# A change to a kernel

A Trainium2 kernel in raw Bass. Each change is traced through the code before it is run; then its result is given, and at the end why.

## The inputs

From the reference program:

~~~python
D_MODEL = 1024
BATCH = 1
SEQ = 512
DEPTH = 1
GRID_W = 64
HEAD_DIM_A = 128
N_Q_HEADS_A = 8
N_KV_HEADS_A = 2
ROPE_THETA = 10000.0
Q_BLOCK = 128
HEAD_DIM_B = 64
N_HEADS_PER_DIL = 4
DIL_PAIRS = ((128, 1), (512, 4), (2048, 16))
N_HEADS_B = N_HEADS_PER_DIL * len(DIL_PAIRS)
BAND_BLOCK = 64
N_REL_BUCKETS = 32
REL_MAX_DIST = 1024
D_FF = 4 * D_MODEL
D_PLE = 256
NORM_EPS = 1e-6
NEG_INF = -1e30
SPLIT_SIZES = (
    N_Q_HEADS_A * HEAD_DIM_A,
    N_KV_HEADS_A * HEAD_DIM_A,
    N_KV_HEADS_A * HEAD_DIM_A,
    N_HEADS_B * HEAD_DIM_B,
    N_HEADS_B * HEAD_DIM_B,
    N_HEADS_B * HEAD_DIM_B,
    D_MODEL,
    D_MODEL,
)
D_IN_PROJ = sum(SPLIT_SIZES)
MEM_LEN = 256
RET_HEADS = 4
RET_HEAD_DIM = 128
RET_WIDTH = RET_HEADS * RET_HEAD_DIM
DIFF_HEADS = 4
DIFF_HALF_DIM = 64
DIFF_V_DIM = 2 * DIFF_HALF_DIM
DIFF_WIDTH = DIFF_HEADS * DIFF_V_DIM
MIX_WIDTH = RET_WIDTH + DIFF_WIDTH
IN_COLS = 4 * RET_WIDTH + 3 * DIFF_WIDTH
MEM_HEADS = 4
D_FF_2 = 2816
EPS = 1e-6
def setup_inputs(seed=0):
    out = dict(first_inputs(seed))
    for name, value in second_inputs(seed + 1).items():
        if name != "x":
            out[name + "_2"] = value
    return out
def setup_inputs(seed=0):
    import zlib
    import numpy as np
    out = dict(_drawn_inputs(seed))
    spreads = {}
    factors = {'norm_mix_g': 6.079,
     'b_gate': 8.0,
     'q_norm_g': 8.0,
     'k_norm_g': 8.0,
     'norm_ple_g': 7.14,
     'norm_ffn1_2': 5.686,
     'ret_norm_2': 8.0,
     'diff_q_norm_2': 8.0,
     'diff_k_norm_2': 8.0,
     'diff_norm_2': 8.0,
     'norm_mem_q_2': 8.0,
     'norm_mem_kv_2': 8.0,
     'mem_q_norm_2': 8.0,
     'mem_k_norm_2': 8.0,
     'norm_ffn2_2': 8.0,
     'norm_out_2': 2.88}
    for name, (base, spread) in spreads.items():
        noise = np.random.default_rng([zlib.crc32(name.encode()), seed]).standard_normal(out[name].shape)
        drawn = base * np.exp(spread * noise) if base else spread * noise
        out[name] = __import__('jax').numpy.asarray(drawn.astype(out[name].dtype))
    for name, factor in factors.items():
        out[name] = (out[name] * factor).astype(out[name].dtype)
    return out
~~~

## The kernel

This version passes the check below. Parts that the changes do not touch are left out, as marked.

~~~python
import math
from contextlib import ExitStack
import numpy as np
import concourse.bass as bass
import concourse.mybir as mybir
from concourse.alu_op_type import AluOpType as ALU
F32 = mybir.dt.float32
R32 = mybir.dt.float32r
I32 = mybir.dt.int32
ACT = mybir.ActivationFunctionType
AX = mybir.AxisListType
P = 128
S = 512
D = 1024
KT = D // P
# ... lines 16 to 19 left out
G_MIX, G_MLP, G_PLE, G_FIN, G_F1, G_MX2, G_MQ, G_MKV, G_F2, G_OUT = (8 * i for i in range(10))
# ... lines 21 to 71 left out
class Signals:
# ... lines 73 to 80 left out
    def up(self, name, *key, by=1):
        n = self.count[name] = self.count.get(name, 0) + by
        self.values[name, key] = n
        return self.sem(name), by
    def at(self, name, *key):
        if not self.known:
            return self.sem(name), 0
        return self.sem(name), self.values[name, key]
    def now(self, name):
        return self.sem(name), self.count.get(name, 0)
class Fresh:
# ... lines 92 to 101 left out
class Quiet:
    def then_inc(self, sem, by):
        return self
    def wait_ge(self, sem, value):
        return self
# ... lines 107 to 123 left out
class Operand:
    def __init__(self, hi, lo, hi_made, lo_made):
        self.hi, self.lo, self.hi_made, self.lo_made = hi, lo, hi_made, lo_made
class Job:
# ... lines 128 to 131 left out
class Block:
# ... lines 133 to 136 left out
class Cycle:
# ... lines 138 to 160 left out
class Kernel:
    def __init__(self, nc, stack, io):
        self.nc, self.stack, self.io, self.names = nc, stack, io, 0
        self.sig = Signals(lambda name: stack.enter_context(nc.semaphore(name)))
        self.up, self.at = self.sig.up, self.sig.at
# ... lines 166 to 173 left out
        self.turns, self.before, self.place_of = {}, {}, self.place_of if known else {}
# ... lines 175 to 200 left out
    def bank(self, name):
        banks = self.place_of[name][0]
        if len(banks) == 1:
            return self.ps[:, banks[0], :]
        return self.ps[:, banks[0]:banks[0] + 2, :].rearrange("p b n -> p (b n)")[:, 0:768]
    def full(self, name):
        return self.sig.sem(f"full{self.place_of[name][0][0]}"), 1
    def filled(self, name):
        if not self.sig.known:
            return self.sig.sem("full0"), 0
        return self.sig.sem(f"full{self.place_of[name][0][0]}"), self.place_of[name][1]
    def drained(self, name):
        return self.sig.sem(f"free{self.place_of[name][0][0]}"), 1
# ... lines 214 to 217 left out
    def memory(self):
        sb, pa, nc = self.sb, self.pa, self.nc
        self.XGh, self.XGl = sb(0, [P, KT, S], R32), sb(16, [P, KT, S], R32)
# ... lines 221 to 226 left out
        self.G = sb(81, [P, N_SMALL])
        self.tiny_all, self.tiny_used = sb(82.5, [P, 1024]), 0
        self.RB, self.RBr, self.ACC = sb(86.5, [P, S]), sb(86.5, [P, S], R32), sb(88.5, [P, S])
        self.tmp = [sb(90.5 + 2 * i, [P, S])[:, :] for i in range(2)]
        self.tmp_r = [sb(90.5 + 2 * i, [P, S], R32)[:, :] for i in range(2)]
        self.X = sb(X_AT, [P, KT, S])
# ... lines 233 to 239 stand in the diff
        self.QA = [pa(kb, [P, 2, S], R32) for kb in (32, 36, 104)]
        self.PAs = [pa(kb, [P, S])[:, :] for kb in (40, 42, 108, 110)]
        self.PTA = (pa(44, [P, 4, S], R32), pa(52, [P, 4, S], R32))
        self.rope, self.rope_k = pa(60, [P, 2, S]), pa(72, [P, 2, S])
        self.qg = [pa(64 + 2 * i, [P, S])[:, :] for i in range(2)]
# ... lines 245 to 248 left out
        self.OA = Operand([pa(72 + 4 * i, [P, S], R32)[:, :] for i in range(8)],
# ... lines 250 to 258 left out
        self.OB = Operand([pa(77 + 2 * i, [P, S], R32)[:, :] for i in range(2)],
# ... lines 260 to 265 left out
        self.M = Operand([pa(32 + 2 * i, [P, S], R32)[:, :] for i in range(8)],
# ... lines 267 to 273 left out
        self.pT, self.YP = pa(78, [P, 2, S]), pa(86, [P, KT, S])
        self.po = Operand([pa(82 + 2 * i, [P, S], R32)[:, :] for i in range(2)],
                          [pa(102 + 2 * i, [P, S], R32)[:, :] for i in range(2)],
                          lambda k: self.at("po_hi", k), lambda k: self.at("po_lo", k))
        self.xg["ple"] = Operand(*self.H[0], *made("ple"))
# ... lines 279 to 284 left out
        self.MIX = Operand([pa(56 + 2 * i, [P, S], R32)[:, :] for i in range(8)],
# ... lines 286 to 288 left out
        self.OM = Operand(self.MIX.hi, self.MIX.lo, lambda k: self.at("om_hi", k), lambda k: self.cleared(("pv_m", k)))
# ... lines 290 to 293 left out
        at = [0, 512, 896, 1152]
# ... lines 295 to 297 left out
        self.memT = pa(102, [P, KT, 256])
        self.mraw = [pa(88 + 2 * i, [P, 2, 256])[:, :, :] for i in range(4)]
        self.mx = Operand([pa(k, [P, 256], R32)[:, :] for k in range(KT)], [pa(8 + k, [P, 256], R32)[:, :] for k in range(KT)],
                          lambda k: self.at("mx_hi", k), lambda k: self.at("mx_lo", k))
        self.memK = [pa(8 * i, [P, KT, 256], R32) for i in range(2)]
# ... lines 303 to 311 left out
        self.dots, self.lam_e, self.unused = tiny(2), tiny(2), tiny(1)
# ... lines 313 to 315 left out
        self.nm = {"mix": norm(16), "mlp": norm(4), "ple": norm(4), "both": norm(8)}
# ... lines 317 to 322 left out
        for v in ("mx2", "mq", "f2"):
# ... lines 324 to 343 left out
    def plan_first(self):
        w, xg, xc, cycle = self.io["w_in"], self.xg["mix"], self.xg["class"], self.cycle
        feat = self.feature_block
        early, j_a, j_oa, j_b = cycle(0, 1, 2, 3, 4, 5, 6), cycle(0, 1), cycle(0, 1, 3), cycle(1, 0)
        self.stage("ka", [feat(w, KA, "ka", xg, early, (0, 1), together=True)])
        self.stage("va", [Block([(w[:, VA:VA + 256], 0)], 8, 256,
                                [Job(("va", i), xg, 0, 256, early, tiles=(i, i + 1)) for i in (0, 2)])])
        qa = [feat(w, QA + P * j, "qa", xg, early if j == 0 else j_a, (j, j + 1)) for j in range(0, 8, 2)]
        ga = [feat(w, GA + P * j, "ga", xg, j_a, (j, j + 1)) for j in range(0, 8, 2)]
# ... lines 353 to 355 left out
        self.stage("oa", [feat(self.io["w_out_a"], P * j, "oa", self.OA, j_oa, (j, j + 1)) for j in range(0, 8, 2)])
# ... lines 357 to 377 left out
        self.stage("ob", [Block([(self.io["w_out_b"], 0)], 2, D, [Job(("ob", j), self.OB, P * j, P, j_o) for j in range(8)])])
        self.stage("out", [feat(self.io["w_out"], P * j, "out", self.M, j_o, (j, j + 1), together=j == 0) for j in range(0, 8, 2)])
        self.plan_ffn("ff", ["w_ff1"], "w_ff2", self.xg["mlp"])
        j_p = cycle(1, 2, 3, 4, 5, 6, 0)
        self.stage("ple", [Block([(self.io["w_ple"], 0)], 2, D, [Job(("ple", j), self.po, P * j, P, j_p) for j in range(8)])])
        self.stage("pg", [feat(self.io["w_ple_gate"], P * j, "pg", self.xg["ple"], j_p, (j, j + 1), together=j == 0)
                          for j in range(0, 8, 2)])
    def plan_ffn(self, name, ups, down, operand, last=False):
        w2, jc = self.io[down], self.cycle(0, 1, 2, 3, 4, 5, 6)
# ... lines 387 to 390 left out
        for g, (t0, n) in enumerate(groups):
            h = Operand(*self.H[g % 2], lambda k, g=g: self.at("h_hi", name, g, k), lambda k, g=g: self.at("h_lo", name, g, k))
            ups_of.append([Block([(self.io[w][:, P * t:P * t + 256], 0)], 8, 256,
# ... lines 394 to 412 left out
    def plan_second(self):
        w, xg, cycle, feat = self.io["w_in_2"], self.xg["mx2"], self.cycle, self.feature_block
        self.plan_ffn("ff1", ["ffn1_w1_2", "ffn1_w3_2"], "ffn1_w2_2", self.xg["both"])
        j2 = cycle(0, 1, 2)
        tok = lambda name, c: Block([(w[:, c:c + 256], 0)], 8, 256,
                                    [Job((*name, m), xg, 0, 256, j2, tiles=(2 * m, 2 * m + 1)) for m in range(2)],
# ... lines 419 to 422 left out
        root = lambda s, n, c: Block([(w[:, c:c + 256], 0)], 8, 256,
                                     [Job(("rqk", s, n, e), xg, P * e, P, j2) for e in range(2)])
        for s in range(2):
            self.stage(("ret", s), [tok(("rv", s), RV + 256 * s), root(s, 1, RK + 256 * s), root(s, 2, RQ + 256 * s)])
            if s == 0:
                self.stage("rg", [feat(w, RG + P * j, "rg", xg, j2, (j, j + 1)) for j in (0, 2)])
        wkv = self.io["mem_w_kv_2"]
# ... lines 430 to 434 left out
        self.stage("out2", [feat(self.io["w_out_2"], P * j, "out2", self.MIX, jo, (j, j + 1)) for j in range(0, 8, 2)])
        jm, jm2, jm3 = cycle(1, 6, 0), cycle(0, 1, 6, 7), cycle(0, 1, 2, 3, 4, 5, 6)
        self.stage("mq", [feat(self.io["mem_w_q_2"], 256 * h, "mq", self.xg["mq"], jm, (2 * h, 2 * h + 1), together=h == 0)
                          for h in range(4)])
        wo, b = self.io["mem_w_o_2"], self.start["mq"] + 4
# ... lines 440 to 445 left out
        self.plan_ffn("ff2", ["ffn2_w1_2", "ffn2_w3_2"], "ffn2_w2_2", self.xg["f2"], last=True)
# ... lines 447 to 513 left out
    def sp_weights(self, sp, new):
        for b, blk in enumerate(self.plan):
# ... lines 516 to 522 left out
            for ap, off in blk.strips:
                sp.dma_start(raw[:, :, off:off + ap.shape[1]], ap.rearrange("(k p) c -> p k c", p=P)).then_inc(
                    *self.up(f"w_in{b % 2}", b, by=16))
    def act_absorb(self, act, new, v, t, place, made, gain=None):
        yield place
        x, xg = self.X[:, t, :], self.xg[v]
        before = {"mix": [], "mlp": [self.filled(("gb", 7))], "ple": [self.filled(("ff", "dn", 2, 7))],
                  "both": [self.filled(("ff", "up", 0, 31))], "mx2": [self.filled(("ff1", "up", 1, 21))],
                  "mq": [self.filled(("rqk", 1, 2, 1))], "f2": [self.filled(("mq", 7))]}[v]
        for w in new(made, *before):
            act.wait_ge(*w)
        act.activation(xg.hi[t], x, ACT.Copy, scale=gain).then_inc(*self.up("xg_hi", v, t))
# ... lines 535 to 543 left out
    def dve_absorb(self, dve, new, v, t, place, made, gain):
        yield place
        xg = self.xg[v]
        for w in new(self.at("xg_hi", v, t), made):
            dve.wait_ge(*w)
        dve.scalar_tensor_tensor(out=xg.lo[t], in0=self.X[:, t, :], scalar=gain, in1=xg.hi[t].bitcast(F32),
# ... lines 550 to 557 left out
    def pe_norm(self, pe, new, v, place, heads=()):
# ... lines 559 to 562 left out
        for w in new(self.absorbed(v, KT - 1)):
# ... lines 564 to 611 left out
    def dve_rows(self, dve, new, rh, rl, r, rows, made, low_made, rows_before, place):
# ... lines 613 to 617 left out
        dve.tensor_tensor(by_token(rows), self.ident.unsqueeze(1).broadcast_to([P, 4, P]), spread4(rh),
                          ALU.mult).then_inc(*self.up(*made))
    def act_rows(self, act, new, rl, low_made, rows, made, rows_before, place):
# ... lines 621 to 625 left out
        done.then_inc(*self.up(*made))
# ... lines 627 to 688 left out
    def sp_begin(self, sp, new):
        yield -3.0
        io, up = self.io, self.up
        x = io["xT"].rearrange("(k p) s -> p k s", p=P)
        w0 = self.plan[0].strips[0][0].rearrange("(k p) c -> p k c", p=P)
        raw = self.RAW[0][:, :].rearrange("p (k c) -> p k c", k=8)
# ... lines 695 to 701 stand in the diff
        sp.dma_start(raw[:, 4:8, :], w0[:, 4:8, :]).then_inc(*up("first_w2", by=16))
        sp.dma_start(self.X[:, 4:6, :], x[:, 4:6, :]).then_inc(*up("x4", by=16))
        sp.dma_start(self.X[:, 6:8, :], x[:, 6:8, :]).then_inc(*up("x6", by=16))
        yield -0.9
        sp.dma_start(self.G[:, n:], io["smalls"][:, n:]).then_inc(*up("smalls", by=16))
        sp.dma_start(self.rope[:, :, :], io["rope"].rearrange("a p s -> p a s")).then_inc(*up("rope", by=16))
        sp.dma_start(self.cst[:, :], io["consts"]).then_inc(*up("consts", by=16))
        sp.dma_start(self.sel[:, :], io["selectors"]).then_inc(*up("selectors", by=16))
        sp.dma_start(self.rel[:, :], io["rel"]).then_inc(*up("rel", by=16))
    def x_loaded(self, t):
        return self.at(("x0", "x1", "x2", "x2", "x4", "x4", "x6", "x6")[t])
# ... lines 713 to 715 left out
    def pe_warm_up(self, pe, new):
        yield -3.0
        for w in new(self.at("zeros"), *self.claim(("warm",), 7)):
            pe.wait_ge(*w)
        for i in range(WARM):
            done = pe.matmul(self.bank(("warm",))[:, 0:P], self.RB[:, 0:P], self.RB[:, 0:P], start=True, stop=True)
# ... lines 722 to 742 stand in the diff
                act.wait_ge(*w)
            act.activation(self.tmp[t % 2], self.X[:, t, :], ACT.Square).then_inc(*self.up("x_sq", t))
        yield 0.4
        for w in new(self.at("consts")):
# ... lines 747 to 763 stand in the diff
                *self.up("xg_lo", "mix", t))
        yield 0.7
        for w in new(self.at("rope"), self.at("smalls")):
            dve.wait_ge(*w)
        for i in range(2):
            g = (G_KA, G_KS)[i]
            dve.tensor_scalar(self.rope_k[:, i, :], self.rope[:, i, :], self.G[:, g:g + 1], None, ALU.mult).then_inc(
                *self.up("rope_k", i))
        yield 1.35
        for i in range(2):
            g = (G_QA, G_QS)[i]
            dve.tensor_scalar(self.rope[:, i, :], self.rope[:, i, :], self.G[:, g:g + 1], None, ALU.mult).then_inc(
# ... lines 776 to 791 left out
    def pool_rotate(self, pool, new, n, rope, rope_made, place):
# ... lines 793 to 796 left out
        pool.tensor_tensor(qs, qs, rope[:, 1, :], ALU.mult).then_inc(*self.up("turned", n))
    def dve_rotate(self, dve, new, name, n, rope, rope_made, place):
# ... lines 799 to 804 left out
        for w in new(self.at("turned", n), self.cleared(name)):
# ... lines 806 to 826 left out
    def head_ev(self, n):
        return self.nm["mix" if n < 10 else "mq"]["ev"]
# ... lines 829 to 863 left out
    def act_values(self, act, new, name, r, r_made, before, place, parts):
# ... lines 865 to 867 left out
        for src, hi, lo, col, made in parts:
            act.activation(hi, self.bank(name)[:, src], ACT.Copy, scale=r[:, col:col + 1]).then_inc(*self.up("v_hi", *made))
    def dve_values(self, dve, new, name, r, place, parts):
        for n, (src, hi, lo, col, made) in enumerate(parts):
# ... lines 872 to 883 left out
        before = [self.filled(("head_sums", n - 2))] if j >= 2 else [self.at("x_acc", 7) if j == 0 else self.filled(("rows", "mix"))]
# ... lines 885 to 915 left out
    def pe_attend_a(self, pe, new, j):
        kv, q, s = j // 4, self.QA[j % 3], self.place_a(j)
        for at, what, i in sorted([(s + 0.14 * i, "score", i) for i in range(4)] + [(s + 0.14 * i + 0.41, "turn", i) for i in range(4)]):
# ... lines 919 to 926 left out
            else:
                n = 4 * j + i
                for w in new(self.at("probs", "a", n), self.at("consts"), *self.claim(("turn_a", j, i), (2, 5)[i % 2])):
                    pe.wait_ge(*w)
                out = self.bank(("turn_a", j, i))
# ... lines 932 to 938 stand in the diff
            pe.wait_ge(*w)
        out = self.bank(("pv_a", j))
        for c in range(4):
            vh, vl = (x[:, c, kv * P:(kv + 1) * P] for x in self.VA)
            pe.matmul(out, vh, hi[:, c, :], start=c == 0, stop=False)
            pe.matmul(out, vh, lo[:, c, :], start=False, stop=False)
            done = pe.matmul(out, vl, hi[:, c, :], start=False, stop=c == 3)
        done.then_inc(*self.full(("pv_a", j)))
# ... lines 947 to 953 stand in the diff
            if what == "low":
                for w in new(self.filled(("qk_a", j, i)), self.at("nrq", j) if j else self.at("first_nrq"), *([self.filled(("turn_a", j - 1, i))] if j else [])):
                    dve.wait_ge(*w)
                dve.tensor_scalar(p, self.bank(("qk_a", j, i)), nrq[:, i:i + 1], None, ALU.mult, ALU.min, accum_out=low).then_inc(
                    *self.drained(("qk_a", j, i)))
# ... lines 959 to 963 left out
                    dve.wait_ge(*w)
                dve.tensor_scalar(p, p, inv, None, ALU.mult).then_inc(*self.up("probs", "a", n))
            else:
                for w in new(self.at("pt_hi", "a", n)):
                    dve.wait_ge(*w)
# ... lines 969 to 975 stand in the diff
            *self.drained(("pv_a", j)))
    def act_attend_a(self, act, new, j):
        s = self.place_a(j)
        for at, what, i in sorted([(s + 0.14 * i + 0.12, "exp", i) for i in range(4)] + [(s + 0.14 * i + 0.47, "turned", i) for i in range(4)]):
            yield at
            n = 4 * j + i
            p, (low, total, inv) = self.PAs[n % 4], self.ua_n[n]
            if what == "exp":
                for w in new(self.cleared(("qk_a", j, i))):
                    act.wait_ge(*w)
                act.activation(p, p, ACT.Exp, bias=low, scale=-1.0, accum_out=total).then_inc(*self.up("exp", "a", n))
            else:
                for w in new(self.filled(("turn_a", j, i)), *([self.filled(("pv_a", j - 1))] if j else [])):
# ... lines 989 to 995 stand in the diff
        act.activation(self.OA.hi[j], self.bank(("pv_a", j)), ACT.Copy).then_inc(*self.up("oa_hi", j))
    def pe_bias_rows(self, pe, new):
        for n, c in enumerate(range(0, 9 * 256, 512)):
            yield 4.75 + 0.12 * n
            k = min(512, 9 * 256 - c)
# ... lines 1001 to 1025 left out
    def sp_bias_rows(self, sp, new):
# ... lines 1027 to 1029 left out
        sp.dma_start(self.bias_rows, self.bias_out[0:12, :]).then_inc(*self.up("bias_rows", by=16))
# ... lines 1031 to 1033 left out
        for h in range(4):
            for g, (s0, s1) in enumerate(((0, 7), (7, 8), (8, 9))):
                src = bass.AP(tensor=self.bias_rows.tensor, offset=((4 * g + h) * 9 + s0) * 256, ap=[[0, P], [1, 256 * (s1 - s0)]])
                sp.dma_start(self.tables[h, :, 256 * s0:256 * s1], src).then_inc(*self.up("bias_tables", by=16))
# ... lines 1038 to 1046 left out
    def act_sigmoids(self, act, new, name, dst, bias, places):
        for j in range(8):
# ... lines 1049 to 1051 left out
            act.activation(dst[:, j, :], dst[:, j, :], ACT.Sigmoid, bias=self.G[:, bias + j:bias + j + 1]).then_inc(
# ... lines 1053 to 1058 left out
    def dve_constants(self, dve, new):
        yield 5.05
        G = self.G
        for w in new(self.at("smalls"), self.filled(("sums", "mix"))):
            dve.wait_ge(*w)
        for k in range(2):
            c = G_LAM + 128 * k
            x = self.ACC[:, 64 * k:64 * k + 64]
            dve.tensor_tensor(x, G[:, c:c + 64], G[:, c + 64:c + 128], ALU.mult).then_inc(*self.up("vector"))
            for w in new(self.sig.now("vector")):
                dve.wait_ge(*w)
            dve.tensor_reduce(self.dots[:, k:k + 1], x, AX.X, ALU.add).then_inc(*self.up("dots", k))
        dve.tensor_tensor(self.GG, G[:, G_FIN:G_FIN + 8], G[:, G_F1:G_F1 + 8], ALU.mult)
        dve.tensor_tensor(self.g_dk, G[:, G_DQ:G_DQ + 1], G[:, G_DK:G_DK + 1], ALU.mult)
        dve.tensor_tensor(self.g_mk, G[:, G_MEMQ:G_MEMQ + 2], G[:, G_MEMK:G_MEMK + 2], ALU.mult)
        dve.tensor_scalar(self.g_do, G[:, G_DIF:G_DIF + 1], 1.0 - LAM_INIT, None, ALU.mult).then_inc(*self.up("constants"))
# ... lines 1075 to 1088 left out
    def act_remake(self, act, new):
        for t in range(KT):
# ... lines 1091 to 1093 left out
            act.activation(classed(self.xg["class"].hi[t]), classes(self.X[:, t, :]), ACT.Copy, scale=self.gain(G_MIX, t)).then_inc(
                *self.up("xg_hi", "class", t))
    def dve_remake(self, dve, new):
        for t in range(KT):
            yield self.remake_place(t) + 1.5 * US
            xg = self.xg["class"]
            for w in new(self.at("xg_hi", "class", t)):
                dve.wait_ge(*w)
            dve.scalar_tensor_tensor(out=classed(xg.lo[t]), in0=classes(self.X[:, t, :]), scalar=self.gain(G_MIX, t),
                                     in1=classed(xg.hi[t].bitcast(F32)), op0=ALU.mult, op1=ALU.subtract).then_inc(
                *self.up("xg_lo", "class", t))
# ... lines 1105 to 1110 left out
        before = [self.at("qkb_lo", u - 2)] if u >= 2 else [self.filled(("head_sums", 9 - u))]
# ... lines 1112 to 1119 left out
        hi, lo = (x[:, n, :] for x in self.QKB[pair])
# ... lines 1121 to 1168 left out
    def sp_biases(self, sp, new):
        for h in range(4):
# ... lines 1171 to 1175 left out
            sp.dma_start(self.bias[h % 2][:, :, :], src).then_inc(*self.up(f"bias{h % 2}", h, by=16))
# ... lines 1177 to 1184 left out
        hi, lo = self.QKB[pair]
# ... lines 1186 to 1242 left out
        hi, lo = self.PTB[u % 2]
# ... lines 1244 to 1280 left out
        before = [self.at("m_lo", j - 4)] if j >= 4 else [self.filled(("pv_b", 1, 7))]
# ... lines 1282 to 1299 left out
    def x_before(self, v, t):
        if v == "mix":
            return [self.at("xg_lo", "class", t), self.at("x_sq", t) if t else self.at("x_first")]
        return [self.at("xg_lo", v, t), self.at("sq", v, t) if t else self.at("acc_first", v)]
    def dve_residual(self, dve, new, name, t, scale, place, before):
        yield place
        x = self.X[:, t, :]
# ... lines 1307 to 1313 left out
    def gain(self, c, t):
        return self.G[:, c + t:c + t + 1]
# ... lines 1316 to 1325 left out
    def dve_relu(self, dve, new, t):
        place, name, slot, g, k = self.relu_place(t), ("ff", "up", 0, t), self.ft[t % 3], t // 8, t % 8
        yield place
        for w in new(self.filled(name), self.rb_made("mlp"), *([self.at("h_lo", "ff", (t - 3) // 8, (t - 3) % 8)] if t >= 3 else
# ... lines 1330 to 1386 left out
    def sp_embedding(self, sp, new):
# ... lines 1388 to 1390 left out
        sp.dma_start(self.pT[:, :, :], self.io["pT"].rearrange("(k p) s -> p k s", p=P)).then_inc(*self.up("pT", by=16))
    def act_embedding(self, act, new):
# ... lines 1393 to 1397 left out
        for j in range(KT):
# ... lines 1399 to 1411 left out
    def dve_pg(self, dve, new, j):
# ... lines 1413 to 1423 left out
        x = self.X[:, j, :]
        dve.tensor_tensor(x, x, slot, ALU.add).then_inc(*self.up("x_gated", j))
        yield place + 5 * US
        for w in new(self.at("xg_hi", "both", j), self.at("constants")):
            dve.wait_ge(*w)
        dve.scalar_tensor_tensor(out=self.xg["both"].lo[j], in0=x, scalar=self.GG[:, j:j + 1],
                                 in1=self.xg["both"].hi[j].bitcast(F32), op0=ALU.mult, op1=ALU.subtract).then_inc(
            *self.up("xg_lo", "both", j))
    def act_pg(self, act, new, j):
# ... lines 1433 to 1438 left out
        x, g = self.X[:, j, :], self.GG[:, j:j + 1]
        for w in new(self.at("x_gated", j), self.at("constants"), self.filled(("ff", "up", 0, 31)), self.filled(("sums", "ple")),
                     self.filled(("rows", "ple")), *([self.at("acc", "both", j - 1)] if j > 1 else [])):
            act.wait_ge(*w)
        act.activation(self.xg["both"].hi[j], x, ACT.Copy, scale=g).then_inc(*self.up("xg_hi", "both", j))
        fin = self.G[:, G_FIN + j:G_FIN + j + 1]
        if j == 0:
            act.activation(self.ACC[:, :], x, ACT.Square).then_inc(*self.up("acc_first", "both"))
            act.activation(self.ACC2[:, :], x, ACT.Square, scale=fin).then_inc(*self.up("acc2_first"))
        else:
            act.activation(self.tmp[0], x, ACT.Square).then_inc(*self.up("sq", "both", j))
# ... lines 1450 to 1452 left out
    def pool_pg(self, pool, new, j):
        yield self.pg_place(j) + 6 * US
        for w in new(self.at("sq", "both", j), self.at("acc", "both", j - 1) if j > 1 else self.at("acc_first", "both")):
            pool.wait_ge(*w)
        pool.tensor_tensor(self.ACC[:, :], self.ACC[:, :], self.tmp[0], ALU.add).then_inc(*self.up("acc", "both", j))
# ... lines 1458 to 1462 left out
    def pe_norm_both(self, pe, new, place):
        yield place
        for w in new(self.at("acc", "both", 7), self.at("acc2", 7), *self.claim(("sums", "both"), 7)):
            pe.wait_ge(*w)
        out = self.bank(("sums", "both"))
# ... lines 1468 to 1470 left out
        done.then_inc(*self.full(("sums", "both")))
        for name, rows, low, at in ((("rows", "both"), self.RBr, self.tmp_r[0], 4), (("rows", "last"), self.RB1r, self.tmp_r[1], 6)):
# ... lines 1473 to 1479 left out
    def dve_norm_both(self, dve, new, place):
        yield place
        q, name = self.nm["both"], ("sums", "both")
# ... lines 1483 to 1496 left out
        yield from self.dve_rows(dve, new, q["rh"], q["rl"], q["r"][:, 0:4], self.RBr[:, :], ("rows_hi", "both"),
                                 ("rl_made", "both"), [self.cleared(("pg", 7))], place)
        yield from self.dve_rows(dve, new, self.rh1, self.rl1, q["r"][:, 4:8], self.RB1r[:, :], ("rows_hi", "last"),
                                 ("rl_made", "last"), [], place)
    def act_norm_both(self, act, new, place):
        yield from self.act_rows(act, new, self.nm["both"]["rl"], ("rl_made", "both"), self.tmp_r[0], ("rows_lo", "both"),
                                 [self.at("acc", "both", 7)], place)
        yield from self.act_rows(act, new, self.rl1, ("rl_made", "last"), self.tmp_r[1], ("rows_lo", "last"),
                                 [self.at("acc2", 7)], place + US)
        for name, rb, at in ((("rows", "both"), self.RB, 2.2), (("rows", "last"), self.RB1, 4)):
# ... lines 1507 to 1510 left out
    def dve_x_normed(self, dve, new, place):
        for k in range(KT):
            yield place + 0.3 * k
            x = self.X[:, k, :]
            for w in new(self.cleared(("rows", "last")), *self.x_before("both", k),
                         *([self.at("sq2", k)] if k else [self.at("acc2_first")])):
                dve.wait_ge(*w)
            dve.scalar_tensor_tensor(out=x, in0=x, scalar=self.G[:, G_FIN + k:G_FIN + k + 1], in1=self.RB1[:, :], op0=ALU.mult,
# ... lines 1519 to 1534 left out
        hi, src = self.PAIR[s][n][0][:, :, e], self.bank(("turn_n", u)).rearrange("p (e q) -> p e q", e=2)
# ... lines 1536 to 1541 left out
    def dve_normed(self, dve, new, s, n, m):
# ... lines 1543 to 1546 left out
        dve.tensor_reduce(q["ss"], self.MIXt[0][u % 2].rearrange("p (a d) -> p a d", d=64), AX.X, ALU.add).then_inc(*self.up("row_sums", "d", u))
        ev = (self.nm["mx2"]["ev"] if n == 1 else self.ev64)[:, 2 * m:2 * m + 2].unsqueeze(2).broadcast_to([P, 2, 4])
        four = lambda x: x.rearrange("p (i a) -> p i a", i=2)
        for w in new(self.at("row_sums", "d", u), self.at("ev", "mx2") if n == 1 else self.at("ev64")):
# ... lines 1551 to 1558 left out
        (hi, lo), src = (x[:, :, e] for x in self.PAIR[s][n]), self.bank(("turn_n", u)).rearrange("p (e q) -> p e q", e=2)
# ... lines 1560 to 1566 left out
    def pool_ev64(self, pool, new, place):
        yield place
        for w in new(self.at("ev", "mx2")):
            pool.wait_ge(*w)
        pool.tensor_scalar(self.ev64, self.nm["mx2"]["ev"], 64.0, None, ALU.mult).then_inc(*self.up("ev64"))
# ... lines 1572 to 1598 left out
    def sp_alibi(self, sp, new):
        for k in range(4):
# ... lines 1601 to 1603 left out
            sp.dma_start(self.alibi[k % 2], self.io["alibi"][:, k, :]).then_inc(*self.up(f"alibi{k % 2}", k, by=16))
    def pe_attend_d(self, pe, new, k, i):
        s, e, n = k // 2, k % 2, P * (i + 1)
        u, at = 4 * k + i, self.unit_d(k, i)
# ... lines 1608 to 1610 left out
        made = [self.cleared(("turn_n", self.normed_n(s, x, y))) for x in (1, 2) for y in range(2)]
        for w in new(*made, *self.claim(names[0], 3), *self.claim(names[1], 7)):
# ... lines 1613 to 1626 left out
    def pe_weigh_d(self, pe, new, k):
        s, e = k // 2, k % 2
        vh, vl = self.PAIR[s][0]
        for g in range(2):
            yield self.unit_d(k, 2 * g + 1) + 0.85
            made = [self.cleared(("turn_d", k, 2 * g)), self.cleared(("turn_d", k, 2 * g + 1)), self.cleared(("dv", s, 0)),
                    self.cleared(("dv", s, 1))]
            for w in new(*made, *(self.claim(("pv_d", k), 5) if g == 0 else [])):
# ... lines 1635 to 1643 left out
        for step, src, after in ((0, None, 0.37), (1, "out_normed", 1.1)):
# ... lines 1645 to 1654 left out
        u, at = 4 * k + i, self.unit_d(k, i)
# ... lines 1656 to 1677 left out
        hi, lo = (x[:, 0:i + 1, i % 2, :] for x in self.PTD)
# ... lines 1679 to 1684 left out
        u, at = 4 * k + i, self.unit_d(k, i)
# ... lines 1686 to 1693 left out
        before = ([self.at("weighed_d", k)] if i >= 2 else [self.filled(("pv_d", k - 1))] if k else [])
# ... lines 1695 to 1698 left out
    def act_finish_d(self, act, new, k):
        at = self.unit_d(k, 3) + 0.85
        turned, sq = (self.MIXt[l][4 + k] for l in range(2))
# ... lines 1702 to 1704 left out
        act.activation(turned, self.bank(("pv_d", k)), ACT.Copy).then_inc(*self.drained(("pv_d", k)))
# ... lines 1706 to 1708 left out
        act.activation(turned, self.bank(("out_turn", k, 0)), ACT.Copy).then_inc(*self.up("osb", k))
# ... lines 1710 to 1714 left out
    def dve_finish_d(self, dve, new, k):
        at, q, sq = self.unit_d(k, 3) + 0.85, self.wd_n[k], self.MIXt[1][4 + k]
# ... lines 1717 to 1725 left out
        dve.tensor_reduce(q["ss"], by_token(sq), AX.X, ALU.add).then_inc(*self.up("row_sums", "out", k))
# ... lines 1727 to 1747 left out
    def dve_rooted(self, dve, new, s, n, e):
# ... lines 1749 to 1751 left out
        for w in new(self.filled(name), self.rb_made("mx2"), *([self.filled(("rows", "mx2")), self.at("acc", "mx2", 7)] if u < 2 else
# ... lines 1753 to 1757 left out
        hi, lo = (x[:, e, :] for x in self.PAIR[s][n])
# ... lines 1759 to 1769 left out
    def dve_rg(self, dve, new, j):
        yield self.rg_place(j)
        for w in new(self.filled(("rg", j)), self.rb_made("mx2"), *[self.filled(("turn_n", u)) for u in range(4, 8)]):
# ... lines 1773 to 1783 left out
    def sp_decay(self, sp, new):
        for k in range(4):
# ... lines 1786 to 1788 left out
            sp.dma_start(self.decay[k % 2], self.io["decay"][:, k, :]).then_inc(*self.up(f"decay{k % 2}", k, by=16))
    def pe_attend_r(self, pe, new, k):
        s, e, at = k // 2, k % 2, self.place_r(k)
# ... lines 1792 to 1812 left out
        for step, src, after in ((0, None, 1.15), (1, "ret_normed", 3.6)):
# ... lines 1814 to 1821 left out
        s, at = k // 2, self.place_r(k)
        for after, what, j in sorted([(0.08 + 0.16 * j, "weigh", j) for j in range(4)] + [(0.27 + 0.16 * j, "low", j) for j in range(4)]):
# ... lines 1824 to 1837 left out
        at = self.place_r(k)
# ... lines 1839 to 1845 left out
    def act_finish_r(self, act, new, k):
        at, turned, sq = self.place_r(k), self.MIXt[0][k], self.MIXt[1][k]
# ... lines 1848 to 1850 left out
        act.activation(turned, self.bank(("pv_r", k)), ACT.Copy).then_inc(*self.drained(("pv_r", k)))
# ... lines 1852 to 1854 left out
        act.activation(turned, self.bank(("ret_turn", k, 0)), ACT.Copy).then_inc(*self.drained(("ret_turn", k, 0)))
# ... lines 1856 to 1858 left out
        act.activation(sq, turned, ACT.Square).then_inc(*self.up("ret_sq", k))
# ... lines 1860 to 1863 left out
    def dve_finish_r(self, dve, new, k):
        at, q, x, sq = self.place_r(k), self.fr_n[k], by_token(self.MIXt[0][k]), self.MIXt[1][k]
# ... lines 1866 to 1868 left out
        dve.tensor_reduce(q["mu"], x, AX.X, ALU.add).then_inc(*self.up("vector"))
# ... lines 1870 to 1875 left out
        dve.tensor_reduce(q["ss"], by_token(sq), AX.X, ALU.add).then_inc(*self.up("row_sums", "ret", k))
# ... lines 1877 to 1886 left out
        dve.scalar_tensor_tensor(out=g, in0=self.bank(("ret_turn", k, 1)), scalar=self.G[:, G_RET:G_RET + 1], in1=g, op0=ALU.mult,
# ... lines 1888 to 1893 left out
        at, q, x = self.place_r(k), self.fr_n[k], by_token(self.MIXt[0][k])
# ... lines 1895 to 1905 left out
    def sp_memory(self, sp, new):
# ... lines 1907 to 1909 left out
        sp.dma_start(self.memT[:, :, :], self.io["memT"].rearrange("(k p) s -> p k s", p=P)).then_inc(*self.up("memT", by=16))
    def act_memory(self, act, new):
        p = self.mem_place() + 1.0
        for k in range(4):
            yield p + 0.25 * k
            src = self.memT[:, 2 * k:2 * k + 2, :].rearrange("p k s -> p (k s)")
            if k == 0:
                for w in new(self.at("memT"), self.filled(("sums", "mx2"))):
# ... lines 1918 to 1923 left out
        for k in range(KT):
# ... lines 1925 to 1952 left out
    def dve_memory(self, dve, new):
# ... lines 1954 to 1961 left out
        for k in range(KT):
# ... lines 1963 to 1984 left out
    def dve_memory_key(self, dve, new, h):
# ... lines 1986 to 1989 left out
        dve.tensor_reduce(q["ss"], self.ACC[:, :].rearrange("p (i d) -> p i d", i=2), AX.X, ALU.add).then_inc(*self.up("row_sums", "mk", h))
# ... lines 1991 to 2025 left out
    def mq_place(self, h, f):
        return self.start["mq"] + h + (0.5 * (f + 1) if h else 1.0 + 0.03 * f) + 0.05
    def place_m(self, h):
        return self.start["mq"] + h + 1.5
    def act_memory_query(self, act, new, h):
        sq = (self.msq[h % 2], self.mem_q2)
        for f in range(2):
            name, hi = ("mq", 2 * h + f), self.MQ[h % 2][0][:, f, :]
# ... lines 2034 to 2037 left out
            if f == 1:
                before.append(self.at("mq_sum", h - 1) if h else self.filled(("rows", "mq")))
# ... lines 2040 to 2045 left out
    def dve_memory_query(self, dve, new, h):
        n, q = 10 + h, self.mq_n[h]
        for f in range(2):
            name, (hi, lo) = ("mq", 2 * h + f), (x[:, f, :] for x in self.MQ[h % 2])
# ... lines 2050 to 2054 left out
        yield from self.dve_head_norm(dve, new, n, q, 256, self.at("ev", "mq"), place)
# ... lines 2056 to 2076 left out
    def pe_attend_m(self, pe, new, h):
        qh, ql = self.MQ[h % 2]
        for at, what, ip in sorted([(self.unit_m(h, ip), "score", ip) for ip in range(2)] +
                                   [(self.unit_m(h, ip) + 0.33, "turn", ip) for ip in range(2)]):
            yield at
            if what == "score":
                name = ("qk_m", h, ip)
                for w in new(self.cleared(("mq", 2 * h)), self.cleared(("mq", 2 * h + 1)), self.cleared(("turn_mk", h)),
# ... lines 2085 to 2103 left out
        hi, lo = self.PTM
# ... lines 2105 to 2180 left out
    def dve_last(self, dve, new, half, t):
        name, x = ("ff2", "last", half, t), self.X[:, t, 256 * half:256 * half + 256]
# ... lines 2183 to 2187 left out
    def act_last(self, act, new, half, t):
        n, cols = 8 * half + t, slice(256 * half, 256 * half + 256)
        x, name = self.X[:, t, cols], ("ff2", "last", half, t)
# ... lines 2191 to 2193 left out
        if t == 0:
            for w in new(self.filled(("sums", "f2"))):
                act.wait_ge(*w)
            act.activation(self.ACC[:, cols], x, ACT.Square).then_inc(*self.up("last_first", half))
        else:
            before = ([self.at("last_sum", half, t - 2)] if t >= 3 else [self.filled(("rows", "f2"))] if not half else
# ... lines 2200 to 2203 left out
        turned = [self.at("last_turned", n - 4)] if n >= 4 else []
        for w in new(*turned):
# ... lines 2206 to 2258 left out
    def sp_last(self, sp, new, half):
        yield self.last_place(half, 7) + 6 * US2
        for i in range(2):
            for w in new(self.cleared(("last_out", half, i, 0)), self.cleared(("last_out", half, i, 1))):
                sp.wait_ge(*w)
            rows = self.io["out"][256 * half + P * i:256 * half + P * i + P, :]
            sp.dma_start(rows, self.result[2 * half + i]).then_inc(*self.up("written", by=16))
# ... lines 2266 to 2268 left out
    def residuals(self):
        out = []
        b = self.start
        for j in range(8):
            out.append((("out", j), j, 1.0, b["out"] + 0.5 * j + (0.55 if j > 1 else 1.03), self.x_before("mix", j), "mlp", G_MLP))
        for name, v_in, scale, v, g_out in (("ff", "mlp", 1.0, "ple", G_PLE), ("ff1", "both", 0.5, "mx2", G_MX2), ("ff2", "f2", 0.5, None, None)):
# ... lines 2275 to 2281 left out
        for j in range(8):
            out.append((("out2", j), j, 1.0, b["out2"] + 0.5 * j + 0.55, self.x_before("mx2", j), "mq", G_MQ))
        for j in range(8):
            at = b["mo"] + 0.5 * j + 0.55 if j >= 4 else b["mo"] + (1.73, 1.83, 1.93, 2.05)[j]
            out.append((("mo", j), j, 1.0, at, self.x_before("mq", j), "f2", G_F2))
        return out
    def free_before(self, v):
        return {"mlp": ([self.filled(("sums", "mix")), self.at("kept_lo", 3)], [self.at("qkb_lo", 10), self.at("qkb_lo", 11)]),
                "ple": ([self.filled(("sums", "mlp"))], [self.filled(("rows", "mlp"))]),
                "mx2": ([self.filled(("sums", "both"))], [self.filled(("rows", "both")), self.filled(("rows", "last"))]),
                "mq": ([self.at("row_sums", "mk", 3)], [self.at("ptr_lo", 3, 2), self.at("ptr_lo", 3, 3)]),
                "f2": ([self.filled(("sums", "mq"))], [self.filled(("rows", "mq")), self.at("mq_sum", 3)])}[v]
    def norm_place(self, v):
        b = self.start
        return {"mix": 1.88, "mlp": b["ff", "up", 0] + 0.3, "ple": b["ple"] + 0.5, "mx2": b["diff", 0] + 0.3, "mq": b["mq"] + 0.3,
                "f2": b["ff2", "up", 0] + 0.3}[v]
    def rb_before(self, v):
        return {"mix": [], "mlp": [self.cleared(("gb", j)) for j in (6, 7)] + [self.at("qkb_lo", 11)],
                "ple": [self.cleared(("ff", "up", 0, 31))],
                "mx2": [self.at("h_sum", "ff1", 21), self.cleared(("ff1", "up", 0, 21))],
                "mq": [self.cleared(("rg", 3)), self.at("rooted_lo", 7)], "f2": []}[v]
    NORMS = ("mix", "mlp", "ple", "mx2", "mq", "f2")
# ... lines 2304 to 2311 left out
        new, s, b = Fresh(), [], self.start
# ... lines 2313 to 2329 left out
    def scalar(self, act):
        new, s, b = Fresh(), [], self.start
        mix, made = self.nm["mix"]["r"], self.at("inverse", id(self.nm["mix"]))
# ... lines 2333 to 2349 left out
        for name, t, scale, place, before, v, g in self.residuals():
# ... lines 2351 to 2375 left out
        new, s, b = Fresh(), [], self.start
        mix = self.nm["mix"]["r"]
# ... lines 2378 to 2395 left out
        for name, t, scale, place, before, v, g in self.residuals():
# ... lines 2397 to 2419 left out
        new, s, b = Fresh(), [], self.start
# ... lines 2421 to 2426 left out
        for name, t, scale, place, before, v, g in self.residuals():
# ... lines 2428 to 2438 left out
        new, s = Fresh(), []
# ... lines 2440 to 2512 left out
def kernel(**inputs):
# ... lines 2514 to 2517 left out
    io = {n: nc.dram_tensor(n, a.shape, F32, kind="ExternalInput").ap() for n, a in arrays.items()}
    io["out"] = nc.dram_tensor("out_0_dram", (S, D), F32, kind="ExternalOutput").ap()
# ... lines 2520 to 2522 left out
~~~

## The check

Each version is built for the chip and then run in the instruction-level simulator with its race detector on. The run must end, and the outputs must be finite and agree with the reference within bounds. A version can fail by a data race, a semaphore race, a deadlock, NaN or inf, wrong values, a read of memory that it has not written, or a refusal by the build. The simulator fills memory that was never written with NaN and refuses most reads of bytes that still belong to an earlier tile.

## Change 1, to the kernel above

~~~diff
--- before.py
+++ after.py
@@ -233,7 +233,8 @@
         self.ps = self.stack.enter_context(nc.psum_tensor("ps", [P, 8, 512], F32))
         xg = ([self.XGh[:, k, :] for k in range(KT)], [self.XGl[:, k, :] for k in range(KT)])
         made = lambda v: ((lambda k: self.at("xg_hi", v, k)), (lambda k: self.at("xg_lo", v, k)))
-        self.xg = {v: Operand(*xg, *made(v)) for v in ("mix", "class", "mlp", "both", "mx2", "mq", "f2")}
+        self.xg = {v: Operand(*xg, *made(v)) for v in ("class", "mlp", "both", "mx2", "mq", "f2")}
+        self.xg["mix"] = Operand(*xg, lambda k: self.at("xg_hi", "mix", k) if k else self.at("xg_first"), made("mix")[1])
         self.TG = pa(0, [P, 8, S])
         self.KA = [pa(16 + 4 * i, [P, 2, S], R32) for i in range(2)]
         self.VA = [pa(24 + 4 * i, [P, 4, 256], R32) for i in range(2)]
@@ -695,7 +696,6 @@
         n = G_MIX + 8
         sp.dma_start(raw[:, 0:2, :], w0[:, 0:2, :]).then_inc(*up("first_w0", by=16))
         sp.dma_start(self.G[:, 0:n], io["smalls"][:, 0:n]).then_inc(*up("gains", by=16))
-        sp.dma_start(self.X[:, 0:1, :], x[:, 0:1, :]).then_inc(*up("x0", by=16))
         sp.dma_start(raw[:, 2:4, :], w0[:, 2:4, :]).then_inc(*up("first_w1", by=16))
         sp.dma_start(self.X[:, 1:2, :], x[:, 1:2, :]).then_inc(*up("x1", by=16))
         sp.dma_start(self.X[:, 2:4, :], x[:, 2:4, :]).then_inc(*up("x2", by=16))
@@ -722,21 +722,25 @@
         done.then_inc(*self.full(("warm",)))
     def act_begin(self, act, new):
         yield -3.0
+        act.dma_start(self.X[:, 0:1, :], self.io["xT"].rearrange("(k p) s -> p k s", p=P)[:, 0:1, :]).then_inc(*self.up("x0", by=16))
         for w in new(self.at("zeros")):
             act.wait_ge(*w)
         act.activation(self.unused, self.RB[:, 0:1], ACT.Square).then_inc(*self.up("warm"))
-        for w in new(self.filled(("warm",)), self.at("warm")):
-            act.wait_ge(*w)
-        act.activation(self.unused, self.bank(("warm",))[:, 0:1], ACT.Copy).then_inc(*self.drained(("warm",)))
-        for t in range(KT):
+        for t in range(1, KT):
             yield -2 + 0.1 * t + 0.01
             for w in new(self.x_loaded(t), self.at("gains")):
                 act.wait_ge(*w)
             act.activation(self.xg["mix"].hi[t], self.X[:, t, :], ACT.Copy, scale=self.G[:, G_MIX + t:G_MIX + t + 1]).then_inc(
                 *self.up("xg_hi", "mix", t))
+        yield -1.2
+        for w in new(self.filled(("warm",)), self.at("warm")):
+            act.wait_ge(*w)
+        act.activation(self.unused, self.bank(("warm",))[:, 0:1], ACT.Copy).then_inc(*self.drained(("warm",)))
         for t in range(KT):
             yield self.square_place(t)
             if t == 0:
+                for w in new(self.x_loaded(0)):
+                    act.wait_ge(*w)
                 act.activation(self.ACC[:, :], self.X[:, 0, :], ACT.Square).then_inc(*self.up("x_first"))
                 continue
             for w in new(*([self.at("x_acc", t - 2)] if t >= 3 else [])):
@@ -747,17 +751,22 @@
             act.wait_ge(*w)
         act.activation(self.ones_r, self.cst[:, 128:256], ACT.Copy).then_inc(*self.up("ones"))
     def square_place(self, t):
-        return -1.15 + 0.02 * t if t < 2 else -0.04 + 0.13 * (t - 2)
+        return -1.15 + 0.02 * t if t < 3 else 0.06 + 0.16 * (t - 3)
     def dve_squares(self, dve, new):
         for t in range(1, KT):
-            yield self.square_place(t) + 0.05
+            yield self.square_place(t) + 0.17
             for w in new(self.at("x_sq", t), self.at("x_acc", t - 1) if t > 1 else self.at("x_first")):
                 dve.wait_ge(*w)
             dve.tensor_tensor(self.ACC[:, :], self.ACC[:, :], self.tmp[t % 2], ALU.add).then_inc(*self.up("x_acc", t))
     def dve_begin(self, dve, new):
+        yield -3.0
+        for w in new(self.x_loaded(0), self.at("gains")):
+            dve.wait_ge(*w)
+        dve.tensor_scalar(self.xg["mix"].hi[0], self.X[:, 0, :], self.G[:, G_MIX:G_MIX + 1], None, ALU.mult).then_inc(
+            *self.up("xg_first"))
         for t in range(KT):
             yield -2 + 0.1 * t + 0.06
-            for w in new(self.at("xg_hi", "mix", t), self.x_loaded(t), self.at("gains")):
+            for w in new(self.at("xg_hi", "mix", t) if t else self.at("xg_first"), self.x_loaded(t), self.at("gains")):
                 dve.wait_ge(*w)
             dve.scalar_tensor_tensor(out=self.xg["mix"].lo[t], in0=self.X[:, t, :], scalar=self.G[:, G_MIX + t:G_MIX + t + 1],
                                      in1=self.xg["mix"].hi[t].bitcast(F32), op0=ALU.mult, op1=ALU.subtract).then_inc(
@@ -932,7 +941,7 @@
                 for c in range(4):
                     done = pe.transpose(out[:, c * P:(c + 1) * P], self.PAs[n % 4][:, c * P:(c + 1) * P], self.ident)
                 done.then_inc(*self.full(("turn_a", j, i)))
-        yield s + 1.04
+        yield s + 1.10
         hi, lo = self.PTA
         for w in new(self.cleared(("turn_a", j, 3)), self.cleared(("turn_a", j, 2)), self.cleared(("va", 2)), self.cleared(("va", 0)),
                      *self.claim(("pv_a", j), 6)):
@@ -947,7 +956,7 @@
     def dve_attend_a(self, dve, new, j):
         s, nrq = self.place_a(j), self.qa_n[j]["n"]
         for at, what, i in sorted([(s + 0.14 * i + 0.07, "low", i) for i in range(4)] + [(s + 0.14 * i + 0.2, "part", i) for i in range(4)]
-                                  + [(s + 0.14 * i + 0.52, "turned", i) for i in range(4)]):
+                                  + [(s + 0.14 * i + 0.55, "turned", i) for i in range(4)]):
             yield at
             n = 4 * j + i
             p, (low, total, inv) = self.PAs[n % 4], self.ua_n[n]
@@ -969,7 +978,7 @@
                 hi, lo = (x[:, :, i * P:(i + 1) * P] for x in self.PTA)
                 dve.tensor_tensor(lo, self.bank(("turn_a", j, i)).rearrange("p (c q) -> p c q", c=4), hi.bitcast(F32),
                                   ALU.subtract).then_inc(*self.drained(("turn_a", j, i)))
-        yield s + 1.32
+        yield s + 1.38
         for w in new(self.at("oa_hi", j)):
             dve.wait_ge(*w)
         dve.tensor_tensor(self.OA.lo[j], self.bank(("pv_a", j)), self.OA.hi[j].bitcast(F32), ALU.subtract).then_inc(
@@ -989,7 +998,7 @@
                     act.wait_ge(*w)
                 act.activation(self.PTA[0][:, :, i * P:(i + 1) * P],
                                self.bank(("turn_a", j, i)).rearrange("p (c q) -> p c q", c=4), ACT.Copy).then_inc(*self.up("pt_hi", "a", n))
-        yield s + 1.26
+        yield s + 1.32
         guard = [self.at("bias_rows")] if j >= 3 else [self.at("turned", 1), self.cleared(("ka", 1)), self.filled(("rows_k", 1))]
         for w in new(self.filled(("pv_a", j)), *guard):
             act.wait_ge(*w)
~~~

### Trace

1. The hunks in order.
 - `self.xg["mix"]` becomes its own Operand on the same XGh/XGl slices; `hi_made(0)` is now `xg_first`.
 - `sp_begin` loses the `x0` DMA of X[:, 0:1, :].
 - `act_begin` issues that DMA at -3.0, makes hi[1..7] only, moves the warm drain (bank 7) to -1.2, and adds a wait on `x0` before `x_first`.
 - `square_place` and the offset in `dve_squares` change.
 - `dve_begin` gains a `tensor_scalar` that writes hi[0] and raises `xg_first`; the wait of lo[0] is renamed.
 - Attention A: PE 1.04 to 1.10, DVE turned 0.52 to 0.55, DVE low part 1.32 to 1.38, ACT high part 1.26 to 1.32. Buffers PTA, OA, banks 2, 5 and 6.

2. Who raises `x0` now? Only `act.dma_start(self.X[:, 0:1, :], ...)` with `by=16`, one DMA on its own semaphore, so 16 means landed. `x_loaded(0)` returns `self.at("x0")`, value 16. The Trainium skill's DMA page allows plain copies from the ACT queue. Source [128, 1, 512] and destination [128, 1, 512] agree. The name `x` in `sp_begin` is still used for x1 to x6.

3. Can the start block itself? ACT emits the DMA before it waits on `zeros`, so the data needs nothing from another engine. DVE's new instruction at -3.0 waits on `x0` and `gains`; `gains` is an SP DMA. Even if the `zeros` producer (line left out) sat behind it on DVE, the DMA is ahead of ACT's wait on `zeros`. No cycle arises there.

4. hi[0] is traced by name. Writer: `dve.tensor_scalar(self.xg["mix"].hi[0], self.X[:, 0, :], self.G[:, G_MIX:G_MIX + 1], None, ALU.mult)`, raising `xg_first` to 1. The operand is SBUF, the scalar is a [P, 1] fp32 column, and the output is R32, a dtype DVE already writes for lo. DVE's lo[0] waits on `xg_first`; this wait is necessary, since the Trainium skill's VectorE page says that the pipeline drain does not make a same-engine read after write safe. PE jobs for ka, va, qa and ga take `self.xg["mix"]`, whose `hi_made(0)` is `xg_first`. The value is x times gain rounded, and lo subtracts that same stored value, so hi + lo still represents the product.

5. Does the missing `("xg_hi", "mix", 0)` break counts? `up` numbers keys in emission order: t=1 gives 1, t=4 gives 4, t=7 gives 7; class t=0 then follows with 8. `at` looks up keys rather than constants, so all later values shift together. A left-out line asking for `("xg_hi", "mix", 0)` would raise a KeyError; the printed users are `dve_begin`, converted, and the Operand, converted. `dve_absorb` takes v from the residual list, which has no "mix".

6. Is reuse of hi[0] by `act_remake` ordered after DVE's write? Its waits are left out. The write precedes lo[0] on DVE and PE's reads through `xg_first`; a remake had already to follow those PE reads of hi and DVE's lo read, which carry the order on.

7. The ACT removals. The old loop's t=0 trip carried the waits on `x0` and `gains`. The `x0` wait returns before `x_first`; `gains` is still waited on at t=1. The `unused` second write still waits on `warm`, and the bank 7 read on `filled(("warm",))`. PE's warm-up needs `zeros` and bank 7 only; the early ka/va jobs cycle banks 0 to 6. So a later drain of bank 7 delays only its next claimant. The norm that uses bank 7 sits near 1.88.

8. Squares. Places: t=0 -1.15, t=1 -1.13, t=2 -1.11, t=3 0.06, t=5 0.38, t=7 0.70. DVE adds: t=1 -0.96, t=2 -0.94, t=3 0.23, t=5 0.55, t=7 0.87. tmp slots: t=1 tmp[1], t=2 tmp[0], t=3 tmp[1] after `x_acc` 1, and t=7 tmp[1] after `x_acc` 5 (DVE at 0.55). Moving t=2 early does not collide, as tmp[0] has no earlier user in this loop. The ACC chain waits on `x_first`, then each previous `x_acc`. DVE's `rope_k` at 0.7 now precedes `x_acc` 7, but waits only on DMAs. `x_acc` 7 at 0.87 remains before the mix norm.

9. X[0] has a new DVE reader. The later overwrite is DVE's residual, with `x_before("mix", 0)` waiting on `xg_lo` class 0 and `x_first`. The new read completes before `xg_first`, which lo[0] has waited for, so the write is covered.

10. Attention A: can the shifted order close a cycle? Within unit j, PE turns lie at s+0.41 to s+0.83, ACT copies at 0.47 to 0.89, DVE lows at 0.55 to 0.97, PV at 1.10, ACT high at 1.32, DVE low at 1.38. Every producer precedes its consumer. `place_a` is left out; as an example take one unit per 1.0. ACT exp(j+1, 1) at 1.26 precedes oa_hi and needs only DVE low at 1.21. DVE part(j+1, 1) at 1.34 and low(j+1, 2) at 1.35 now precede oa_lo at 1.38; the first needs that exp, the second PE's score at 1.28 and turn_a(j, 2), both after or before PV without needing oa_lo.

11. Shorter spacing, 0.5: ACT turned(j+1, 0) at 0.97 waits on PV j at PE 1.10. Between them PE runs turn(j+1, 1) at 1.05, needing probs made from exp at 0.76 and bank 5 drained by turned(j, 3) at 0.97 on DVE. No return edge to ACT's blocked copy. A turn(j+1, 2) before 1.10, that is a spacing below 0.41, would close a cycle.

12. PTA and bank 6 reuse. ACT's copy waits `filled(("pv_a", j - 1))`, DVE's low part waits on `pt_hi`; PV waits on both final `cleared` turns and claims bank 6, drained by oa_lo of j-1. These waits carry the order whatever the places. OA.hi[0] still has the `turned` and `ka` guards over `rope_k`; only its place moved.

13. Weighing. The riskiest new access is DVE's write of hi[0], read by PE and by DVE itself; it is closed by `lambda k: ... self.at("xg_first")` and by the converted wait in `dve_begin`. Remaining doubt lies in left-out users of the old key and in unseen places between the moved ones. The forecast is that the version passes.

Verdict before the run: it passes the check (chance of passing: 88 in 100).

### Result

The version passed the check. It also gave the right result on a Trainium2 chip.

## Why change 1 passed

A near version failed with a data race:

~~~text
RaceCondition: Single-core race (core 0)
READ(m20_68) without proper synchronization with prior op WRITE(m20_68) that updates x0 to 16, but this READ only waited on x0 >= 0. The prior op is SDMA packets on HWDGE queue of Activation (qActDynamicHW) engines 0,1,2,3,4,5,6,7,8,9,10,11,12,13,14,15 (#0 on engine 0).
Prior Instruction I-13315 : ACT DMACopy out=[dt.float32@m20_68_set:[[4096, 128], [1, 512]]] in=[dt.float32@xT_set:[[512, 128], [1, 512]]] queue=qActDynamicHW mode=Copy oob_is_err=True cce_op=AluOpType.bypass single_packet=False ant_dge_precooked=True  update:S[x0]+=16
[cut]
~~~

From that version to this one:

~~~diff
--- before.py
+++ after.py
@@ -740,4 +740,6 @@
             yield self.square_place(t)
             if t == 0:
+                for w in new(self.x_loaded(0)):
+                    act.wait_ge(*w)
                 act.activation(self.ACC[:, :], self.X[:, 0, :], ACT.Square).then_inc(*self.up("x_first"))
                 continue
~~~

The easiest place to break was ACT's first read of `self.X[:, 0, :]`. The change moves the load onto ACT's own queue, through `act.dma_start(self.X[:, 0:1, :], ...)`. It also drops t=0 from the hi loop, whose `self.x_loaded(t)` had been ACT's wait on `x0`. The next ACT read of that slice is `act.activation(self.ACC[:, :], self.X[:, 0, :], ACT.Square)`.

In this version `for w in new(self.x_loaded(0))` stands directly before that Square. It waits for `x0` at 16, the one DMA's full increment.

The near version lacks only those two lines. Its message names the write, I-13315 `ACT DMACopy` of [128, 512] floats, raising `x0` to 16, and a READ that "only waited on x0 >= 0". The reader is not printed. It is likely the Square, since the DVE readers in `dve_begin` wait on `self.x_loaded(0)`.

The rule is in the Trainium skill's DMA page and agrees with the message: only the full completion increment shows that the data has landed, so having issued a DMA does not by itself let an engine read its data. ACT's waits on `x1` and later loads do not stand in for it, because those are separate DMAs issued by SP, each raising its own semaphore, and nothing orders their completion against that of the `x0` load.

The other new access, DVE's write of hi[0], is covered by `xg_first`, on which lo[0] waits and which `hi_made(0)` hands to the matmul jobs.

The trace in hindsight. The forecast was right. Step 7 decided it: it listed the `x0` and `gains` waits that went with the old t=0 trip and found the first "returns before `x_first`"; step 2 had settled the value 16. Step 13 ranked the DVE write of hi[0] as riskiest, while the near run broke on the X[0] read.



Step 6 rests on the left-out waits of `act_remake`, step 7 partly on the unseen bank of the mix norm, and steps 10 and 11 on assumed spacings of `place_a`. The pass settles, for this build, that no left-out line needed the old `("xg_hi", "mix", 0)` key and that the real spacing closes no cycle.

To carry over. When a load moves to the queue of an engine that also reads the data, and that engine's first use is removed, check that its next read of those bytes is still behind a wait that covers the DMA's full completion count.
